# A change to a kernel

A Trainium2 kernel in Tile. Each change is traced through the code before it is run; then its result is given, and at the end why.

## The inputs

From the reference program:

~~~python
D_MODEL = 1024
BATCH = 1
SEQ = 256
DEPTH = 2
HEAD_DIM = 64
A_HEADS = 4
IDX_HEADS = 8
IDX_DIM = 64
DSA_TOPK_MAX = 256
DSA_IDX_SCALE = (IDX_HEADS ** -0.5) * (IDX_DIM ** -0.5)
B_HEADS = 4
MOBA_BLOCK = 256
MOBA_TOPK = 3
MOBA_Q_CHUNK = 64
C_HEADS = 8
Q_BLOCK = 128
D_FF = 2816
ROPE_THETA = 10000.0
RMS_EPS = 1e-6
A_WIDTH = A_HEADS * HEAD_DIM
B_WIDTH = B_HEADS * HEAD_DIM
C_WIDTH = C_HEADS * HEAD_DIM
MIX_WIDTH = A_WIDTH + B_WIDTH + C_WIDTH
IN_SIZES = (A_WIDTH, HEAD_DIM, HEAD_DIM, IDX_HEADS * IDX_DIM, IDX_DIM, IDX_HEADS,
            B_WIDTH, B_WIDTH, B_WIDTH,
            C_WIDTH, C_WIDTH, C_WIDTH, C_HEADS, C_WIDTH)
IN_WIDTH = sum(IN_SIZES)
kernel_name = "hybrid_dsa_moba_fox_macaron"
_drawn_inputs = setup_inputs
def setup_inputs(seed: int = 0) -> dict:
    key = jax.random.key(seed)
    ks = jax.random.split(key, 24)
    def w(k, shape, fan_in):
        return jax.random.normal(k, shape, jnp.float32) * (fan_in ** -0.5)
    def gain(k, shape):
        return 1.0 + 0.05 * jax.random.normal(k, shape, jnp.float32)
    return {
        "x": jax.random.normal(ks[0], (BATCH, SEQ, D_MODEL), jnp.float32),
        "ffn1_norm": gain(ks[1], (DEPTH, D_MODEL)),
        "ffn1_w_gate": w(ks[2], (DEPTH, D_MODEL, D_FF), D_MODEL),
        "ffn1_w_up": w(ks[3], (DEPTH, D_MODEL, D_FF), D_MODEL),
        "ffn1_w_down": w(ks[4], (DEPTH, D_FF, D_MODEL), D_FF),
        "mix_norm": gain(ks[5], (DEPTH, D_MODEL)),
        "w_in": w(ks[6], (DEPTH, D_MODEL, IN_WIDTH), D_MODEL),
        "forget_bias": jax.random.uniform(ks[7], (DEPTH, C_HEADS), jnp.float32, 1.0, 4.0),
        "a_q_norm": gain(ks[8], (DEPTH, HEAD_DIM)),
        "a_k_norm": gain(ks[9], (DEPTH, HEAD_DIM)),
        "b_q_norm": gain(ks[10], (DEPTH, HEAD_DIM)),
        "b_k_norm": gain(ks[11], (DEPTH, HEAD_DIM)),
        "c_q_norm": gain(ks[12], (DEPTH, HEAD_DIM)),
        "c_k_norm": gain(ks[13], (DEPTH, HEAD_DIM)),
        "w_out": w(ks[14], (DEPTH, MIX_WIDTH, D_MODEL), MIX_WIDTH),
        "ffn2_norm": gain(ks[15], (DEPTH, D_MODEL)),
        "ffn2_w_gate": w(ks[16], (DEPTH, D_MODEL, D_FF), D_MODEL),
        "ffn2_w_up": w(ks[17], (DEPTH, D_MODEL, D_FF), D_MODEL),
        "ffn2_w_down": w(ks[18], (DEPTH, D_FF, D_MODEL), D_FF),
    }
def setup_inputs(seed=0):
    import zlib
    import numpy as np
    out = dict(_drawn_inputs(seed))
    spreads = {}
    factors = {'a_q_norm': 6.051,
     'a_k_norm': 5.381,
     'b_q_norm': 6.539,
     'b_k_norm': 7.018,
     'c_q_norm': 6.051,
     'c_k_norm': 5.632}
    for name, (base, spread) in spreads.items():
        noise = np.random.default_rng([zlib.crc32(name.encode()), seed]).standard_normal(out[name].shape)
        drawn = base * np.exp(spread * noise) if base else spread * noise
        out[name] = __import__('jax').numpy.asarray(drawn.astype(out[name].dtype))
    for name, factor in factors.items():
        out[name] = (out[name] * factor).astype(out[name].dtype)
    return out
~~~

## The kernel

This version passes the check below. Parts that the changes do not touch are left out, as marked.

~~~python
import itertools
from contextlib import ExitStack
import numpy as np
import concourse.bass as bass
import concourse.tile as tile
from concourse import mybir
from concourse._compat import with_exitstack
F32 = mybir.dt.float32
F32R = mybir.dt.float32r
I32 = mybir.dt.int32
AF = mybir.ActivationFunctionType
ALU = mybir.AluOpType
AX = mybir.AxisListType
PSUM = bass.MemoryType.PSUM
P = 128
S = 256
D = 1024
KT = D // P
DFF = 2816
NF = DFF // P
DEPTH = 2
HD = 64
TOPK = 64
EPS = 1e-6
NEG = -1e30
IDX_SCALE = (8 ** -0.5) * (64 ** -0.5)
RSQRT_MAGIC = 1597463007.0 - (1 << 22) - (1 << 30)
RAW_BUFS = 5
SPLIT_BUFS = 8
HID_BUFS = 6
NC = DFF // 512
HELD = 6
OUT_TAIL = 3
AC_ORDER = """
# ... lines 35 to 39 left out
HALVES_AHEAD = 2
WARM = 6
BRIDGE = 3
B_TURN, A_ROPE, B_STEP, A_ROOT, A_TURN, SUMS_STEP, MASK_STEP = 18.5, 19.1, 20, 24, 26.8, 25.3, 28.4
CHUNKS = [
# ... lines 45 to 53 left out
OUT_ORDER = [2, 3, 0, 1, 4, 5, 6, 7]
class Weights:
    def __init__(self, tc, raw_pool, split_pool):
        self.nc = tc.nc
        self.raw_pool, self.split_pool = raw_pool, split_pool
        self.raws, self.units = [], []
        self.raw_tiles, self.split_tiles, self.srcs = {}, {}, {}
        self.left = []
        self.by_hand = 0
        self.n_dma = self.n_raw_done = self.n_split = self.n_low = self.n_used = 0
    def add_raw(self, shape, parts):
        self.raws.append((shape, parts))
        self.left.append(0)
        return len(self.raws) - 1
    def add_unit(self, raw, view, n, shape):
        self.units.append((raw, view, n, shape))
        self.left[raw] += 1
    def issue(self):
        while self.n_dma < len(self.raws) and self.n_dma < self.n_raw_done + RAW_BUFS:
            shape, parts = self.raws[self.n_dma]
            n = shape[0] * shape[1]
            t = self.raw_pool.tile([P, 2048], F32, name="raw", tag="raw")
            self.raw_tiles[self.n_dma] = t[:, :n].rearrange("p (a b) -> p a b", a=shape[0])
            if self.n_dma >= self.by_hand:
                for i in range(len(parts)):
                    self.load(self.n_dma, i)
            self.n_dma += 1
    def load(self, raw, i):
        at, src = self.raws[raw][1][i]
        self.nc.sync.dma_start(self.raw_tiles[raw][at], src)
    def pump(self, count=1, low=None):
        for _ in range(count):
            if self.n_split - self.n_used >= SPLIT_BUFS - 1:
                return
            if self.n_split < len(self.units):
                self.high()
            if self.n_low < self.n_split - (self.n_split < len(self.units)):
                self.low(low)
    def high_tiles(self):
        raw, view, n, shape = self.units[self.n_split]
        src = view(self.raw_tiles[raw])
        h = self.split_pool.tile([P, 1024], F32R, name="wh", tag="wh")
        l = self.split_pool.tile([P, 1024], F32R, name="wl", tag="wl")
        hv = h[:, :n].rearrange("p (a b) -> p a b", a=shape)
        lv = l[:, :n].rearrange("p (a b) -> p a b", a=shape)
        self.split_tiles[self.n_split] = (hv, lv)
        self.srcs[self.n_split] = src
        self.n_split += 1
        return src, hv, lv
    def high(self):
        src, hv, _ = self.high_tiles()
        self.nc.scalar.copy(hv, src)
    def low(self, engine=None):
        hv, lv = self.split_tiles[self.n_low]
        (engine or self.nc.vector).tensor_tensor(lv, self.srcs[self.n_low], hv.bitcast(F32), op=ALU.subtract)
        self.low_done()
    def low_done(self):
        del self.srcs[self.n_low]
        raw = self.units[self.n_low][0]
        self.n_low += 1
        self.left[raw] -= 1
        if self.left[raw] == 0:
            self.n_raw_done += 1
            self.issue()
    def take(self):
        while self.n_low <= self.n_used:
            self.low()
        r = self.split_tiles.pop(self.n_used)
        self.n_used += 1
        return r
@with_exitstack
def kernel_body(ctx: ExitStack, tc: tile.TileContext, x, ffn1_norm, ffn1_w_gate, ffn1_w_up, ffn1_w_down,
# ... lines 126 to 128 left out
    cp = ctx.enter_context(tc.tile_pool(name="cp", bufs=1))
    raw_pool = ctx.enter_context(tc.tile_pool(name="raw", bufs=RAW_BUFS))
    split_pool = ctx.enter_context(tc.tile_pool(name="split", bufs=SPLIT_BUFS))
    xp = ctx.enter_context(tc.tile_pool(name="xp", bufs=1))
    hp = ctx.enter_context(tc.tile_pool(name="hp", bufs=HID_BUFS))
    tp = ctx.enter_context(tc.tile_pool(name="tp", bufs=9))
    sm = ctx.enter_context(tc.tile_pool(name="sm", bufs=4))
    at = ctx.enter_context(tc.tile_pool(name="at", bufs=1))
    pp = ctx.enter_context(tc.tile_pool(name="pp", bufs=4))
    dram = ctx.enter_context(tc.tile_pool(name="dram", bufs=1, space=bass.MemoryType.DRAM))
    psum = ctx.enter_context(tc.tile_pool(name="psum", bufs=4, space=PSUM))
    ctx.enter_context(tc.manual_schedule())
    V, A, G, T = nc.vector, nc.scalar, nc.gpsimd, nc.tensor
    def bank(tag):
        return psum.tile([P, 512], F32, name="ps_" + tag, tag=tag)
    def tmp(n):
        return tp.tile([P, 512], F32, name="tmp", tag="tmp")[:, :n]
    trunk = xp.tile([P, 2, D], F32, name="trunk")
    cst = cp.tile([P, 512], F32, name="cst")
    ident = cp.tile([P, P], F32, name="ident")
    rows, more_rows = tmp(P)[:16], tmp(P)[:32]
    gT = cp.tile([P, 48], F32, name="gT")
    def load_gains(to, g, eng):
        eng.dma_start(to, g.rearrange("l (k p) -> (l k) p", p=P))
    def turn_gains():
        ps = bank("gu")
        T.transpose(ps[:, :16], rows, ident[:16, :16])
        V.tensor_copy(gT[:, 0:16], ps[:, :16])
    ones = cp.tile([P, P], F32, name="ones")
    G.memset(ones, 1.0)
    minus_half = cp.tile([P, 32], F32, name="minus_half")
# ... lines 160 to 162 left out
    def load_x(mp):
        cols = slice(256 * mp, 256 * mp + 256)
        nc.sync.dma_start(trunk[:, :, cols], x[0].rearrange("(t p) d -> p t d", p=P)[:, :, cols])
    load_x(0)
    load_gains(rows, ffn1_norm, nc.scalar)
    A.activation(tmp(P), ones, AF.Exp)
    def head_gains(l):
        gb = cp.tile([P, 6, HD], F32, name="gb", tag="gb")
        for i, g in enumerate((a_q_norm, a_k_norm, b_q_norm, b_k_norm, c_q_norm, c_k_norm)):
            nc.sync.dma_start(gb[:, i], bass.AP(tensor=g.tensor, offset=g.offset + l * HD, ap=[[0, P], [1, HD]]))
        return gb
    W = Weights(tc, raw_pool, split_pool)
    def add_ffn(wg, wu, wd, first=False):
        gsrc, usrc, dsrc = (w.rearrange("(k p) c -> p k c", p=P) for w in (wg, wu, wd))
        def units(r, us=(0, 1)):
            for i in us:
                W.add_unit(r, lambda r, i=i: r[:, 2 * i:2 * i + 2], D, 2)
        def chunk(c, hf, kind, cuts=(slice(0, 4),)):
            ks = slice(4 * hf, 4 * hf + 4)
            if c < NC:
                parts = [((gsrc if kind == "g" else usrc)[:, ks, 512 * c:512 * c + 512], 0)]
            else:
                parts = [(gsrc[:, ks, 512 * c:], 0), (usrc[:, ks, 512 * c:], 256)]
            return W.add_raw((4, 512), [(np.s_[:, k, o:o + v.shape[2]], v[:, k]) for k in cuts for v, o in parts])
        def downs(n):
            for _ in range(0, n, 2):
                k = done[0]
                done[0] += 2
                r = W.add_raw((2, D), [(np.s_[:], dsrc[:, k:k + 2, :])])
                for i in range(2):
                    W.add_unit(r, lambda r, i=i: r[:, i:i + 1, :], D, 1)
        done = [0]
        for c in range(NC):
            if first and c == 0:
                each = [slice(k, k + 1) for k in range(4)]
                r = [chunk(c, 0, kind, each) for kind in "gu"]
                for i in range(2):
                    for kind in range(2):
                        units(r[kind], (i,))
                for kind in "gu":
                    units(chunk(c, 1, kind, (slice(0, 2), slice(2, 4))))
                continue
            for hf in range(2):
                units(chunk(c, hf, "g"))
            units(chunk(c, 0, "u"))
            if c:
                downs(2 if c == NC - 1 else 4)
            units(chunk(c, 1, "u"))
        units(chunk(NC, 0, "gu"))
        downs(2)
        units(chunk(NC, 1, "gu"))
        downs(HELD)
    def add_mixer(wi, wo):
        isrc = wi.rearrange("(k p) c -> p k c", p=P)
        osrc = wo.rearrange("(k p) c -> p k c", p=P)
        for _, cols in CHUNKS:
            n = sum(c[1] for c in cols)
            for hf in range(2):
                r = W.add_raw((4, n), [(np.s_[:, :, o:o + w], isrc[:, 4 * hf:4 * hf + 4, c:c + w])
                                       for c, w, o in cols])
                for i in range(2):
                    W.add_unit(r, lambda r, i=i: r[:, 2 * i:2 * i + 2, :], 2 * n, 2)
        for j in range(0, 8, 2):
            k0 = OUT_ORDER[j]
            r = W.add_raw((2, D), [(np.s_[:], osrc[:, k0:k0 + 2, :])])
            for i in range(2):
                W.add_unit(r, lambda r, i=i: r[:, i:i + 1, :], D, 1)
    for l in range(DEPTH):
        add_ffn(ffn1_w_gate[l], ffn1_w_up[l], ffn1_w_down[l], l == 0)
        add_mixer(w_in[l], w_out[l])
        add_ffn(ffn2_w_gate[l], ffn2_w_up[l], ffn2_w_down[l])
    W.by_hand = 4
# ... lines 235 to 244 left out
    for m in range(2):
        W.load(2, m)
    load_gains(more_rows[0:16], mix_norm, nc.sync)
    load_gains(more_rows[16:32], ffn2_norm, nc.sync)
    for m in range(2):
        W.load(3, m)
    W.n_raw_done += RAW_BUFS - 4
    W.issue()
    fb = cp.tile([P, DEPTH, 8], F32, name="fb")
    def load_small():
        nc.sync.dma_start(cst, const)
        nc.sync.dma_start(fb, bass.AP(tensor=forget_bias.tensor, offset=forget_bias.offset,
                                      ap=[[0, P], [8, DEPTH], [1, 8]]))
    tri = cst[:, 0:128]
    future = cst[:, 128:256]
    cs = cst[:, 256:512].rearrange("p (t c) -> p t c", t=2)
    causal = cp.tile([P, 3 * P], F32, name="causal")
    cq = [at.tile([P, 8, HD], F32, name=f"cq{t}", tag=f"cq{t}") for t in range(2)]
    ck = [at.tile([P, 8, HD], F32, name=f"ck{t}", tag=f"ck{t}") for t in range(2)]
    va = [at.tile([P, 8, HD], F32, name=f"va{t}", tag=f"va{t}") for t in range(2)]
    vA = [at.tile([P, HD], F32, name=f"vA{t}", tag=f"vA{t}") for t in range(2)]
    vB = [at.tile([P, 4, HD], F32, name=f"vB{t}", tag=f"vB{t}") for t in range(2)]
    def mm(o, l, r, start, stop):
        T.matmul(o, l, r, start=start, stop=stop, skip_group_check=True)
    def mm3(o, lhs, rhs, start, stop):
        mm(o, lhs[0], rhs[0], start, False)
        mm(o, lhs[0], rhs[1], False, False)
        mm(o, lhs[1], rhs[0], False, stop)
    def rsqrt(dst, src, per, n, tag):
        y = sm.tile([P, 32], F32, name="y_" + tag, tag="y_" + tag, bufs=1)[:, :n]
        V.tensor_scalar(dst, src, per, EPS, op0=ALU.mult, op1=ALU.add)
        G.tensor_tensor(y, dst, minus_half[:, :n], op=ALU.pow)
        return y
    class Norm:
        def __init__(self, which, l):
            self.col = 16 * which + 8 * l
            self.x = xp.tile([P, KT, 2, S], F32R, name="xhl", tag="xhl")
            self.h, self.l = self.x[:, :, 0], self.x[:, :, 1]
            self.ss = sm.tile([P, 4], F32, name="ss4", tag="ss4")
        def high(self, m, src):
            A.activation(self.h[:, m], src, AF.Copy, scale=gT[:, self.col + m:self.col + m + 1])
        def low(self, m, src):
            V.scalar_tensor_tensor(self.l[:, m], src, gT[:, self.col + m:self.col + m + 1],
                                   self.h[:, m].bitcast(F32), op0=ALU.mult, op1=ALU.subtract)
        def turn(self, mp):
            ps = bank("acc").rearrange("p (m s) -> p m s", m=2)
            for t in range(2):
                for i in range(2):
                    T.transpose(ps[:, i, t * P:(t + 1) * P], trunk[:, t, (2 * mp + i) * P:(2 * mp + i + 1) * P], ident)
            return ps
        def half(self, c):
            ps = [self.turn(2 * c + i) for i in range(2)]
            srcs = [(4 * c + i, ps[i // 2][:, i % 2]) for i in range(4)]
            for m, src in srcs:
                self.high(m, src)
            for m, src in srcs:
                self.low(m, src)
            for t in range(2):
                self.squares(t, c)
        def squares(self, t, c):
            A.activation(tmp(512), trunk[:, t, 512 * c:512 * c + 512], AF.Square,
                         accum_out=self.ss[:, 2 * c + t:2 * c + t + 1])
        def sums(self):
            a = sm.tile([P, 2], F32, name="msq", tag="msq")
            V.tensor_tensor(a, self.ss[:, 0:2], self.ss[:, 2:4], op=ALU.add)
            self.r = rsqrt(a, a, 1.0 / D, 2, "n")
    def more_gains():
        ps = bank("acc")
        T.transpose(ps[:, :32], more_rows, ident[:32, :32])
        A.copy(gT[:, 16:48], ps[:, :32])
    def to_memory(tiles, n, name):
        sc = dram.tile([len(tiles) * P, 4, n * 32], F32, name=name, tag=name, bufs=2)
        for t, x in enumerate(tiles):
            o = tmp(n * P)
            V.transpose(o.rearrange("p (j b c) -> p b j c", j=4, b=n), x.rearrange("p (b j c) -> p b j c", b=n, j=4))
            nc.sync.dma_start(sc[t * P:(t + 1) * P], o.rearrange("p (j x) -> p j x", j=4))
        return sc
    def from_memory(sc, to, eng):
        for j in range(4):
            eng.dma_start(to[32 * j:32 * j + 32], sc[:, j].rearrange("(i r) x -> r i x", r=32))
    def tokens(o, q, hid, w, start, stop, cols=slice(0, 512)):
        t, c = q % 2, q // 2
        mm3(o, [h[:, t * P:(t + 1) * P] for h in hid], [v[:, 0, 512 * c + cols.start:512 * c + cols.stop] for v in w],
            start, stop)
    def residual(q, ps, factor, cols=slice(0, 512)):
        t, c = q % 2, q // 2
        d = trunk[:, t, 512 * c + cols.start:512 * c + cols.stop]
        V.scalar_tensor_tensor(d, ps, factor, d, op0=ALU.mult, op1=ALU.add)
        return d
    def ffn(norm, nxt, aside=None, first=False):
        hid, due, step = {}, [], [0]
        def after(n, fn):
            due.append((step[0] + n, fn))
        def stepped(pumps=2):
            step[0] += 1
            for x in [x for x in due if x[0] <= step[0]]:
                due.remove(x)
                x[1]()
            W.pump(pumps)
        def down(k):
            w = W.take()
            for q in range(4):
                tokens(acc[q], q, hid[k], w, k == 0, False)
            del hid[k]
            stepped()
        def finish(ks, early):
            ws = [(k, W.take()) for k in ks]
            dst = out[0].rearrange("(t p) d -> p t d", p=P)
            n = len(ks) - 2
            for q in range(3):
                for k, w in ws[:n]:
                    tokens(acc[q], q, hid[k], w, False, False)
                if q < len(early):
                    early[q]()
            for q in range(4):
                for c in ((0, 512),) if q < 3 else ((0, 256), (256, 512)):
                    c = slice(*c)
                    o = bank("gu")[:, :S] if c.start else acc[q][:, c]
                    if c.start:
                        residual(q, acc[q][:, c], 0.25, c)
                    for k, w in ws[n if q < 3 else 0:]:
                        tokens(o, q, hid[k], w, c.start > 0 and k == ks[0], k == ks[-1], c)
                    d = residual(q, o, 0.25, c)
                    at = 512 * (q // 2) + c.start
                    nc.sync.dma_start(dst[:, q % 2, at:at + c.stop - c.start], d)
        def part(ps, k, w, t):
            ts = slice(t * P, (t + 1) * P)
            mm3(ps[t], (norm.h[:, k, ts], norm.l[:, k, ts]), [v[:, k % 2] for v in w], k == 0, k == KT - 1)
        def unit(ps, u, between=None):
            w = W.take()
            for k in (2 * u, 2 * u + 1):
                for t in range(2):
                    part(ps, k, w, t)
                if between and k == 0:
                    between()
        def gate(ps, t, n):
            a = tmp(n)
            A.activation(a, ps[t][:, :n], AF.Tanh, scale=hr[:, t:t + 1])
            V.scalar_tensor_tensor(a, a, 1.0, ps[t][:, :n], op0=ALU.add, op1=ALU.mult)
            return a
        def up(a, u, t):
            V.scalar_tensor_tensor(a, u, r2[:, t:t + 1], a, op0=ALU.mult, op1=ALU.mult)
        def back(k0, n, sc):
            hT = at.tile([P, 8, 32 * n], F32, name="hT", tag="kT")
            from_memory(sc, hT, A)
            def split():
                for m in range(n):
                    x = hT[:, :, 32 * m:32 * m + 32]
                    hh = hp.tile([P, S], F32R, name="hh", tag="hh")
                    hl = hp.tile([P, S], F32R, name="hl", tag="hl")
                    by = lambda y: y.rearrange("p (a r) -> p a r", a=8)
                    A.copy(by(hh), x)
                    V.tensor_tensor(by(hl), x, by(hh).bitcast(F32), op=ALU.subtract)
                    hid[k0 + m] = (hh, hl)
            return split
        def opening():
            low = [W.high_tiles() for _ in range(4)]
            banks = [[bank("gu") for _ in range(2)] for _ in range(2)]
            def split(i, kk, high, E):
                src, h, l = low[i]
                high(h[:, kk], src[:, kk])
                E.tensor_tensor(l[:, kk], src[:, kk], h[:, kk].bitcast(F32), op=ALU.subtract)
            def products(i, k):
                _, h, l = low[2 * (k // 2) + i]
                for n, (x, w) in enumerate(((norm.h, h), (norm.l, h), (norm.h, l))):
                    for t in range(2):
                        mm(banks[i][t], x[:, k, t * P:(t + 1) * P], w[:, k % 2], k == 0 and n == 0, False)
            def turn(mp):
                ps = []
                for m in (2 * mp, 2 * mp + 1):
                    ps.append(bank("acc")[:, :S])
                    for t in range(2):
                        T.transpose(ps[-1][:, t * P:(t + 1) * P], trunk[:, t, m * P:(m + 1) * P], ident)
                return ps
            def parts(mp, ps):
                for i in range(2):
                    norm.high(2 * mp + i, ps[i])
                for i in range(2):
                    norm.low(2 * mp + i, ps[i])
            def squares(c):
                for t in range(2):
                    norm.squares(t, c)
# ... lines 427 to 429 left out
            for k in range(4):
                split(2 * (k // 2), k % 2, G.tensor_copy, V)
                split(2 * (k // 2) + 1, k % 2, A.copy, G)
                products(0, k)
                if k:
# ... lines 435 to 450 left out
        hr = sm.tile([P, 2], F32, name="hr", tag="hr")
        r2 = sm.tile([P, 2], F32, name="r2", tag="r2")
        def factors():
            V.tensor_scalar(hr, norm.r, 0.5, None, op0=ALU.mult)
            V.tensor_tensor(r2, norm.r, norm.r, op=ALU.mult)
        acc = None
        for c in range(NC):
            ps = g0 if first and c == 0 else [bank("gu") for _ in range(2)]
            for u in range(2 if first and c == 0 else 0, 4):
                unit(ps, u, None if c or first else lambda: norm.half(1))
                if c == 0 and u == 1:
                    norm.sums()
                if u < 3:
                    stepped()
            if c == 0:
                factors()
            a = [gate(ps, t, 512) for t in range(2)]
            stepped()
            ps = u0 if first and c == 0 else [bank("gu") for _ in range(2)]
            if first and c == 0:
                more_gains()
            for u in range(2 if first and c == 0 else 0, 4):
                unit(ps, u)
                if u < 3:
                    stepped()
                if u == 1 and c:
                    acc = acc or [bank("acc") for _ in range(4)]
                    for k in range(4 * c - 4, 4 * c - (2 if c == NC - 1 else 0)):
                        down(k)
            for t in range(2):
                up(a[t], ps[t], t)
            sc = to_memory(a, 4, "hd")
            stepped()
            def read(c=c, sc=sc):
                after(2, back(4 * c, 4, sc))
            after(2, read)
            if c == 0 and first:
                load_small()
            if c == 1 and aside:
                aside()
        ps = [bank("gu") for _ in range(2)]
        for u in range(2):
            unit(ps, u)
            stepped()
        for k in range(4 * NC - 6, 4 * NC - 4):
            down(k)
        ws = [W.take() for _ in range(2)]
        a = []
        for t in range(2):
            for k in range(4, KT):
                part(ps, k, ws[k // 2 - 2], t)
            a.append(gate(ps, t, S))
            up(a[t], ps[t][:, S:], t)
        sc = to_memory(a, 2, "hd2")
        stepped()
        stepped()
        ks = list(range(4 * NC - 4, NF))
        kept = []
        early = (lambda: kept.append(back(4 * NC, 2, sc)), lambda: kept[0]())
        return tail(acc, hid, ks, 0.25, nxt, None, early) if nxt else finish(ks, early)
    def tail(acc, rhs, ks, factor, make_norm, late=None, early=()):
        nxt = make_norm()
        ws = dict(zip(ks, [W.take() for _ in ks]))
        def part(q, some):
            for k in some:
                tokens(acc[q], q, rhs[k], ws[k], False, k == ks[-1])
        ahead = [0] * 4
        if late:
            part(0, ks[:2])
            part(1, ks[:1])
            late()
            part(1, ks[1:2])
            part(2, ks[:1])
            ahead = [2, 2, 1, 0]
        if early:
            ahead = [len(ks) - 2] * 3 + [0]
            for q in range(3):
                part(q, ks[:ahead[q]])
                if q < len(early):
                    early[q]()
        for q in range(4):
            part(q, ks[ahead[q]:])
            residual(q, acc[q], factor)
            if q == 2:
                nxt.half(0)
        W.pump()
        return nxt
    tab = at.tile([P, 4, 2, 2, HD], F32, name="tab")
    gc = at.tile([P, HD], F32, name="gc")
    gq = at.tile([P, HD], F32, name="gq")
# ... lines 541 to 553 left out
    eighth = cp.tile([P, HD], F32, name="eighth")
    G.memset(eighth, HD ** -0.5)
    def mixer(l, norm, nxt):
        side, count = [], itertools.count()
        step = [0]
        def at_step(n, fn):
            side.append((n, next(count), fn))
        def run_side():
            due = sorted(x for x in side if x[0] <= step[0])
            for x in due:
                x[2]()
            side[:] = [x for x in side if x[0] > step[0]]
        def heads(ap, n):
            return ap.rearrange("p (h d) -> p h d", h=n)
        def rope(x, ta, tb, E=G):
            n = x.shape[1]
            bc = lambda a: a[:, None, :].to_broadcast([P, n, a.shape[1]])
            b = tp.tile([P, S], F32, name="swapped", tag="swapped", bufs=2)
            b = heads(b[:, :n * HD], n)
            G.tensor_tensor(b[:, :, 0:32], x[:, :, 32:64], bc(tb[:, 0:32]), op=ALU.mult)
            G.tensor_tensor(b[:, :, 32:64], x[:, :, 0:32], bc(tb[:, 32:64]), op=ALU.mult)
            E.tensor_tensor(x, x, bc(ta), op=ALU.mult)
            E.tensor_tensor(x, x, b, op=ALU.add)
        def scale_heads(dst, x, rs):
            n = dst.shape[1]
            wide = x.to_broadcast([P, n, HD]) if x.shape[1] < n else x
            G.tensor_tensor(dst, wide, rs[:, :, None].to_broadcast([P, n, HD]), op=ALU.mult)
        def squares(ps, t, n):
            sq = tmp(64 * n)
            A.activation(sq, ps, AF.Square, scale=norm.r[:, t:t + 1])
            return heads(sq, n)
        def square_sums(ss, sq):
            V.tensor_reduce(ss, sq, axis=AX.X, op=ALU.add)
        def head_rs(ss, n, tag):
            return rsqrt(ss, ss, 1.0 / HD, n, tag)
        def minus(rs, n, tag):
            m = sm.tile([P, 32], F32, name="minus_" + tag, tag="minus_" + tag, bufs=1)[:, :n]
            G.tensor_scalar(m, rs, -1.0, None, op0=ALU.mult)
            return m
        def evac(dst, ps, t, scale=None):
            A.activation(dst, ps, AF.Copy, scale=norm.r[:, t:t + 1])
        def pairs_T(dst, xs):
            n = dst.shape[1]
            for j in range(0, n, 2):
                m = min(2, n - j)
                ps = bank("acc")
                for i in range(m):
                    for t in range(2):
                        T.transpose(ps[:, i * S + t * P:i * S + (t + 1) * P],
                                    xs[t][:, (j + i) * P:(j + i + 1) * P], ident)
                A.copy(dst[:, j:j + m], ps[:, :m * S].rearrange("p (h s) -> p h s", h=m))
        def products(bs, cols, q, k, start):
            for e, b in enumerate(bs):
                rows_ = slice(HD * e, HD * (e + 1))
                mm(b[:, cols], q[rows_], k[rows_], start, True)
        st = {}
        def post_iq(ps):
            rot = [[hp.tile([P, S], F32, name="iqr", tag="hl") for _ in range(2)] for t in range(2)]
            for t in range(2):
                for jj in range(2):
                    evac(rot[t][jj], ps[t][:, jj * S:(jj + 1) * S], t)
                    rope(heads(rot[t][jj], 4), cs[:, t, 0:64], cs[:, t, 64:128], V)
            def turn_iq(jj):
                if jj == 0:
                    st["iqT"] = at.tile([P, 4, S], F32, name="iqT", tag="kT")
                pairs_T(st["iqT"][:, 2 * jj:2 * jj + 2], [rot[t][jj] for t in range(2)])
            for jj in range(2):
                at_step(8 + jj, lambda jj=jj: turn_iq(jj))
        def post_ib(ps):
            ss = sm.tile([P, 2, 4], F32, name="ssbq", tag="ss")
            st["iw"] = at.tile([P, 2, 8], F32, name="iw", tag="iw")
            lf = at.tile([P, 2, 8], F32, name="lf", tag="lf")
            la = at.tile([P, 2, 8], F32, name="la", tag="la")
            small = [at.tile([P, 80], F32, name=f"ix{t}", tag=f"ix{t}") for t in range(2)]
            rot = [hp.tile([P, S], F32, name="bqr", tag="hl") for _ in range(2)]
            ikd = [at.tile([P, 2, HD], F32, name=f"ikd{t}", tag=f"kd{t}") for t in range(2)]
# ... lines 630 to 639 left out
            for t in range(2):
                evac(rot[t], ps[t][:, 72:328], t)
                sq.append(squares(ps[t][:, 72:328], t, 4))
                rope(heads(rot[t], 4), tab[:, 2, 0, t], tab[:, 2, 1, t])
            def bq_norm():
                for t in range(2):
                    square_sums(ss[:, t], sq[t])
                st["rb"] = minus(head_rs(ss.rearrange("p t h -> p (t h)"), 8, "bq"), 8, "b")
            at_step(10.6, bq_norm)
            def bq_turn():
                st["bqT"] = at.tile([P, 2, S], F32, name="bqT", tag="qs")
                pairs_T(st["bqT"], rot)
            at_step(B_TURN, bq_turn)
            def log_sigmoid():
                A.activation(la, lf, AF.Abs)
                A.activation(la, la, AF.Exp, scale=-1.0)
                A.activation(la, la, AF.Ln, bias=1.0)
                A.activation(small[0][:, 0:1], ones[:, 0:1], AF.Exp)
# ... lines 658 to 660 left out
            st["ikT"] = at.tile([P, 1, S], F32, name="ikT", tag="ikT")
# ... lines 662 to 680 left out
            def index_begin():
                st["score"] = [at.tile([P, P * (t + 1)], F32, name=f"score{t}", tag=f"score{t}") for t in range(2)]
                st["cmask"] = [causal[:, 0:P], causal[:, P:]]
# ... lines 684 to 686 left out
            def topk():
                m8 = [sm.tile([P, 8], F32, name="m8", tag="m8") for t in range(2)]
                for t in range(2):
                    V.max(out=m8[t], in_=st["score"][t])
                for t in range(2):
                    V.match_replace(out=st["score"][t], in_to_replace=m8[t], in_values=st["score"][t],
                                    imm_value=-3e38)
            def amask():
                am = at.tile([P, 3 * P], F32, name="amask", tag="amask")
                V.tensor_scalar(am[:, P:2 * P], st["score"][1][:, 0:P], -2e38, None, op0=ALU.is_gt)
                for t in range(2):
                    V.scalar_tensor_tensor(am[:, 2 * t * P:(2 * t + 1) * P], st["score"][t][:, t * P:(t + 1) * P],
                                           -2e38, future, op0=ALU.is_gt, op1=ALU.max)
                V.tensor_scalar(am, am, NEG, None, op0=ALU.mult)
                st["amask"] = am
# ... lines 702 to 704 left out
            def cumsum():
                b = bank("acc")
                mm(b[:, 0:16], tri, lf.rearrange("p t h -> p (t h)"), True, False)
                mm(b[:, 8:16], ones, lf[:, 0], False, True)
                st["nf"] = at.tile([P, 16], F32, name="nf", tag="nf")
                A.activation(st["nf"], b[:, 0:16], AF.Copy, scale=-1.0)
            def forget_rows():
                b = bank("acc")
                for t in range(2):
                    T.transpose(b[:8, t * P:(t + 1) * P], st["nf"][:, 8 * t:8 * t + 8], ident)
                fT = at.tile([8, 3 * P], F32, name="fT", tag="fT")
                A.copy(fT[:, 0:P], b[:8, 0:P])
                A.copy(fT[:, P:3 * P], b[:8, :S])
                st["fd"] = dram.tile([8, 3 * P], F32, name="fd", tag="fd")
                A.dma_start(st["fd"], fT)
            def mask_tiles():
                m = at.tile([P, 4, 3 * P], F32, name="fmask", tag="kT")
                g = at.tile([P, 2, 3 * P], F32, name="gmask", tag="gmask")
                st["fmask"] = [m[:, 0:2], m[:, 2:4], g]
                spread(m, 0)
                spread(g, 4)
# ... lines 726 to 728 left out
        def spread(m, h):
            rows_ = st["fd"][h:h + m.shape[1]]
            A.dma_start(m, bass.AP(tensor=rows_.tensor, offset=rows_.offset, ap=[[0, P]] + list(rows_.ap)))
        def add_causal(j):
            m = st["fmask"][j].rearrange("p h (b c) -> p h b c", b=3)[:, :, 0:3:2]
            both = causal.rearrange("p (b c) -> p b c", b=3)[:, None, 0:3:2].to_broadcast([P, 2, 2, P])
            G.tensor_tensor(m, m, both, op=ALU.add)
        def post_a(ps):
            ss = sm.tile([P, 2, 5], F32, name="ssa", tag="ss")
            rot = [hp.tile([P, S], F32, name="aqr", tag="hl") for _ in range(2)]
            ak = [at.tile([P, 1, HD], F32, name=f"ak{t}", tag=f"ak{t}") for t in range(2)]
            akd = [at.tile([P, 2, HD], F32, name=f"akd{t}", tag=f"kd{t}") for t in range(2)]
# ... lines 741 to 746 left out
            def a_rope(t):
                rope(heads(rot[t], 4), tab[:, 0, 0, t], tab[:, 0, 1, t])
                rope(ak[t], tab[:, 1, 0, t], tab[:, 1, 1, t])
            for t in range(2):
                at_step(A_ROPE + t, lambda t=t: a_rope(t))
            def a_norm():
                for t in range(2):
                    square_sums(ss[:, t], sq[t])
                rs = head_rs(ss.rearrange("p t h -> p (t h)"), 10, "a")
                for t in range(2):
                    scale_heads(akd[t], ak[t], rs[:, 5 * t + 4:5 * t + 5])
                st["ra"] = minus(rs, 10, "a")
            at_step(A_ROOT, a_norm)
            def a_turn():
                st["aqT"] = at.tile([P, 2, S], F32, name="aqT", tag="qs")
                st["akT"] = at.tile([P, 1, S], F32, name="akT", tag="ikT")
                pairs_T(st["aqT"], rot)
                pairs_T(st["akT"], [d.rearrange("p a b -> p (a b)") for d in akd])
            at_step(A_TURN, a_turn)
        def post_b(ps):
            ss = sm.tile([P, 2, 4], F32, name="ssbk", tag="ss")
            rot = [hp.tile([P, S], F32, name="bkr", tag="hl") for _ in range(2)]
# ... lines 769 to 774 left out
            def bk_norm():
                for t in range(2):
                    square_sums(ss[:, t], sq[t])
                rs = head_rs(ss.rearrange("p t h -> p (t h)"), 8, "bk")
                for t in range(2):
                    x = heads(rot[t], 4)
                    scale_heads(x, x, rs[:, 4 * t:4 * t + 4])
            def bk_turn():
                st["bkT"] = at.tile([P, 2, S], F32, name="bkT", tag="kT")
                pairs_T(st["bkT"], rot)
            at_step(14.8, bk_norm)
            at_step(B_TURN, bk_turn)
            def qk_b(kind, h):
                return st["bqT"][:, h // 2], st["bkT"][:, h // 2]
            run_heads([("B", h) for h in range(4)], qk_b, lambda: bank("acc"), lambda i, fn: at_step(B_STEP + i, fn))
        c_ss = at.tile([P, 2, 2, 8], F32, name="c_ss", tag="c_ss")
        def c_sums(i, dst, ps, when):
            sq = []
            for t in range(2):
                evac(dst[t], heads(ps[t], 8), t)
                sq.append(squares(ps[t], t, 8))
            def sums():
                for t in range(2):
                    square_sums(c_ss[:, i, t], sq[t])
            at_step(when, sums)
        def post_ck(ps):
            c_sums(0, ck, ps, 21)
        def post_cq(ps):
            c_sums(1, cq, ps, 25)
            for t in range(2):
                q = cq[t]
                G.tensor_tensor(q, q, gc[:, None, :].to_broadcast([P, 8, HD]), op=ALU.mult)
            def c_norm():
                rs = head_rs(c_ss.rearrange("p i t h -> p (i t h)"), 32, "c")
                for t in range(2):
                    for i, d in enumerate((ck, cq)):
                        x = d[t]
                        scale_heads(x, x, rs[:, 16 * i + 8 * t:16 * i + 8 * t + 8])
            at_step(25.7, c_norm)
        hr = sm.tile([P, 2], F32, name="hr", tag="hr")
        at_step(22.3, lambda: V.tensor_scalar(hr, norm.r, 0.5, None, op0=ALU.mult))
        def post_cv(ps):
            for t in range(2):
                A.activation(va[t], heads(ps[t], 8), AF.Copy, scale=hr[:, t:t + 1])
        def post_cg(ps):
            spare = xp.tile([P, 4096], F32, name="spare", tag="xhl")
            st["cT"] = spare[:, :2048].rearrange("p (h c s) -> p h c s", h=4, c=2)
            st["sg"] = spare[:, 2048:3072].rearrange("p (i m r) -> p i m r", i=8, m=4)
            st["fmask"].append(spare[:, 3072:3840].rearrange("p (h c) -> p h c", h=2))
            st["gate"] = [tmp(512) for _ in range(2)]
            for t in range(2):
                A.activation(st["gate"][t], ps[t], AF.Tanh, scale=hr[:, t:t + 1])
            spread(st["fmask"][3], 6)
            st["add"] = add_causal
        def run_heads(hs, qk, take, emit=None):
            pj, pt, op, sums, bs = {}, {}, {}, {}, {}
            def scores(i):
                kind, h = hs[i]
                if h % 2:
                    return
                q, k = qk(kind, h)
                bs[i], bs[i + 1] = take(), take()
                for cols, qs, ks in ((slice(0, P), slice(0, P), slice(0, P)),
                                     (slice(P, 3 * P), slice(P, S), slice(0, S))):
                    products((bs[i], bs[i + 1]), cols, q[:, qs], k[:, ks], cols.start == 0)
            def masks(i):
# ... lines 841 to 844 left out
                nm = sm.tile([P, 2], F32, name="nm", tag="nm")
# ... lines 846 to 853 left out
            def exps(i):
                s, nm = pj[i]
                p = pp.tile([P, 3 * P], F32, name="p", tag="p")
                sums[i] = sm.tile([P, 2], F32, name="sums", tag="ri")
                for t, c in enumerate((slice(0, P), slice(P, 3 * P))):
                    A.activation(p[:, c], s[:, c], AF.Exp, bias=nm[:, t:t + 1], scale=-1.0,
                                 accum_out=sums[i][:, t:t + 1])
                pj[i] = p
            def divide(i, act=False):
                p, r = pj[i], sums.pop(i)
                V.reciprocal(r, r)
                for t, c in enumerate((slice(0, P), slice(P, 3 * P))):
                    if act:
                        A.activation(p[:, c], p[:, c], AF.Copy, scale=r[:, t:t + 1])
                    else:
                        V.tensor_scalar(p[:, c], p[:, c], r[:, t:t + 1], None, op0=ALU.mult)
            def flip(i, copy=A.copy):
                b = take()
                for j in range(3):
                    T.transpose(b[:, j * P:(j + 1) * P], pj[i][:, j * P:(j + 1) * P], ident)
                d = pp.tile([P, 3 * P], F32, name="pT", tag="pT")
                copy(d, b[:, :3 * P])
                pt[i] = d[:, :2 * P], d[:, 2 * P:]
                del pj[i]
            def flip_pair(i):
                d = tab.rearrange("p a b t d -> p (a b t d)")[:, :6 * P]
                blocks([pj.pop(2 * i + e) for e in range(2)], 3, "pd", d.rearrange("p (i x) -> p i x", i=8))
                d = d.rearrange("p (e i b c) -> p e i b c", e=2, i=4, b=3)
                for e in range(2):
                    x = d[:, e].rearrange("p i b c -> p b i c")
                    pt[2 * i + e] = x[:, 0:2], x[:, 2]
            def values(i):
                kind, h = hs[i]
                if i % 2 == 0:
                    return
                b = op[i // 2] = take()[:, :S]
                ds = [pt.pop(i - 1), pt.pop(i)]
                for t in range(2):
                    qs = slice(t * P, S)
                    for j, d in enumerate(ds):
                        v = vA[t] if kind == "A" else (vB if kind == "B" else va)[t][:, h - 1 + j]
                        mm(b[HD * j:HD * (j + 1), qs], v, d[t], t == 0, t == 1)
            def outT(i):
# ... lines 897 to 899 left out
                if kind == "C":
                    o = pp.tile([P, S], F32, name="o", tag="o", bufs=2)
# ... lines 902 to 904 left out
                if k < 6:
                    hh = hp.tile([P, S], F32R, name="oh", tag="hh")
                    hl = hp.tile([P, S], F32R, name="ol", tag="hl")
                else:
                    both = tp.tile([P, 512], F32R, name="ohl", tag="tmp")
# ... lines 910 to 912 left out
                def low():
                    V.tensor_tensor(hl, b, hh.bitcast(F32), op=ALU.subtract)
# ... lines 915 to 917 left out
            for fn, whens in ((scores, (-0.9, -0.9, -0.1, -0.1)), (masks, (-0.2, -0.8, 1.9, 1.5)),
                              (exps, (1.65, -0.65, 2.5, 2.9)), (divide, (2.4, 2, 3.1, 4.3)),
                              (flip, (4.1, 4.7, 5.8, 5.3)), (values, (6.7, 6.7, 6.4, 6.4)), (outT, (9.7, 7.8))):
                for i, when in enumerate(whens):
                    emit(when, (lambda i=i: outT(i)()) if fn is outT else lambda fn=fn, i=i: fn(i))
        oT = {}
        posts = dict(iq=post_iq, ib=post_ib, a=post_a, b=post_b, ck=post_ck, cq=post_cq, cv=post_cv, cg=post_cg)
        for name, cols in CHUNKS:
            n = sum(c[1] for c in cols)
            ps = [bank("gu") for _ in range(2)]
            for u in range(4):
                w = W.take()
# ... lines 930 to 940 left out
                run_side()
                W.pump(2 if name == "iq" else 1)
            posts[name](ps)
        while side:
# ... lines 945 to 947 left out
        def out_halves():
            todo = [(j, 0) for j in range(HALVES_AHEAD)] + [(j, 1) for j in range(HALVES_AHEAD)]
            todo += [(j, hf) for j in range(HALVES_AHEAD, 8 - OUT_TAIL) for hf in range(2)]
            w = {}
            for j, hf in todo:
                if hf == 0:
                    w[j] = W.take()
                for q in (2 * hf, 2 * hf + 1):
                    tokens(acc[q], q, oT[OUT_ORDER[j]], w[j], j == 0, False)
                    yield
# ... lines 958 to 960 left out
        def take():
            i = given.pop(0)
            if i >= 4:
                return acc[i - 2]
            if i not in banks:
                banks[i] = bank("gu")
            return banks[i]
        def c_T(j, copy):
            b = take()
            for c, src in enumerate((cq, ck)):
                for t in range(2):
                    T.transpose(b[:, c * S + t * P:c * S + (t + 1) * P], src[t][:, 2 * j:2 * j + 2], ident)
            copy(cT[:, j], b.rearrange("p (c s) -> p c s", c=2))
        def blocks(tiles, n, name, to):
            from_memory(to_memory(tiles, n, name), to, nc.sync)
        def turn_gate(_):
            blocks(st["gate"], 4, "gd", st["sg"].rearrange("p i m r -> p i (m r)"))
        def qk_ac(kind, h):
            if kind == "A":
                return st["aqT"][:, h // 2], st["akT"][:, 0]
            return cT[:, h // 2, 0], cT[:, h // 2, 1]
        hs = [("A", h) for h in range(4)] + [("C", h) for h in range(8)]
        scores, masks, exps, divide, flip, flip_pair, values, outT = run_heads(hs, qk_ac, take)
        run = dict(q=lambda i: next(halves), w=lambda i: W.pump(), m=masks, e=exps, d=divide, D=lambda i: divide(i, True),
                   T=flip_pair, t=turn_gate,
                   s=lambda i: scores(2 * i), f=flip, F=lambda i: flip(i, V.tensor_copy),
                   g=lambda i: c_T(i, A.copy), G=lambda i: c_T(i, V.tensor_copy),
                   v=lambda i: values(2 * i + 1),
                   o=lambda i: outT(i)(), a=st["add"])
        for word in AC_ORDER:
            name, _, where = word.partition(".")
            given.extend(int(c) for c in where)
            run[name[0]](int(name[1:] or 0))
        banks.clear()
        return tail(acc, oT, OUT_ORDER[8 - OUT_TAIL:], 1.0, nxt, lambda: outT(len(hs) // 2 - 1)())
    def before_mixer(l):
        if l == 0:
            V.memset(causal[:, P:2 * P], 0.0)
            for t in range(2):
                V.tensor_scalar(causal[:, 2 * t * P:(2 * t + 1) * P], future, NEG, None, op0=ALU.mult)
        mixer_tables(l)
    warm = bank("gu")
    def warm_up(n, begin=False):
        for i in range(n):
            mm(warm[:, :P], ones, ones, begin and i == 0, i == n - 1)
# ... lines 1006 to 1008 left out
    for l in range(DEPTH):
        norm = ffn(norm, lambda: Norm(1, l), lambda: before_mixer(l), l == 0)
        norm = mixer(l, norm, lambda: Norm(2, l))
        norm = ffn(norm, (lambda: Norm(0, l + 1)) if l + 1 < DEPTH else None)
_INS = ["x", "ffn1_norm", "ffn1_w_gate", "ffn1_w_up", "ffn1_w_down", "mix_norm", "w_in", "forget_bias",
        "a_q_norm", "a_k_norm", "b_q_norm", "b_k_norm", "c_q_norm", "c_k_norm", "w_out",
        "ffn2_norm", "ffn2_w_gate", "ffn2_w_up", "ffn2_w_down"]
def _constants(np):
    inv = (1.0 / np.power(10000.0, np.arange(0, HD, 2, dtype=np.float64) / HD)).astype(np.float32)
    ang = np.arange(S, dtype=np.float32)[:, None] * inv[None, :]
    c, s = np.cos(ang), np.sin(ang)
    rot = np.concatenate([c, c, -s, s], axis=1).astype(np.float32).reshape(2, P, P)
    i = np.arange(P)
    return np.ascontiguousarray(np.concatenate(
        [i[:, None] <= i[None, :], i[None, :] > i[:, None], rot[0], rot[1]], axis=1), dtype=np.float32)
def kernel(**inputs):
# ... lines 1025 to 1029 left out
    for name in _INS + ["const"]:
        a = _constants(np) if name == "const" else np.ascontiguousarray(inputs[name])
        arrays[f"in_{name}_dram"] = a
        args.append(nc.dram_tensor(f"in_{name}_dram", a.shape, mybir.dt.from_np(a.dtype),
                                   kind="ExternalInput").ap())
    args.append(nc.dram_tensor("out_0_dram", (1, S, D), F32, kind="ExternalOutput").ap())
# ... lines 1036 to 1040 left out
~~~

## The check

Each version is built for the chip and then run in the instruction-level simulator with its race detector on. The run must end, and the outputs must be finite and agree with the reference within bounds. A version can fail by a data race, a semaphore race, a deadlock, NaN or inf, wrong values, a read of memory that it has not written, or a refusal by the build. The simulator fills memory that was never written with NaN and refuses most reads of bytes that still belong to an earlier tile. Tile gives a tile its slot at its first write; tiles of one tag take their slots in the order in which the code first writes them, while other ready work may be reordered; a deadlock over slots is found when the kernel is built.

## Change 1, to the kernel above

~~~diff
--- before.py
+++ after.py
@@ -208,9 +208,9 @@
             if c:
                 downs(2 if c == NC - 1 else 4)
             units(chunk(c, 1, "u"))
-        units(chunk(NC, 0, "gu"))
+        for hf in range(2):
+            units(chunk(NC, hf, "gu"))
         downs(2)
-        units(chunk(NC, 1, "gu"))
         downs(HELD)
     def add_mixer(wi, wo):
         isrc = wi.rearrange("(k p) c -> p k c", p=P)
@@ -312,13 +312,12 @@
         ps = bank("acc")
         T.transpose(ps[:, :32], more_rows, ident[:32, :32])
         A.copy(gT[:, 16:48], ps[:, :32])
-    def to_memory(tiles, n, name):
-        sc = dram.tile([len(tiles) * P, 4, n * 32], F32, name=name, tag=name, bufs=2)
-        for t, x in enumerate(tiles):
-            o = tmp(n * P)
-            V.transpose(o.rearrange("p (j b c) -> p b j c", j=4, b=n), x.rearrange("p (b j c) -> p b j c", b=n, j=4))
-            nc.sync.dma_start(sc[t * P:(t + 1) * P], o.rearrange("p (j x) -> p j x", j=4))
-        return sc
+    def memory(n, name):
+        return dram.tile([2 * P, 4, n * 32], F32, name=name, tag=name, bufs=2)
+    def to_memory(sc, t, x, n):
+        o = tmp(n * P)
+        V.transpose(o.rearrange("p (j b c) -> p b j c", j=4, b=n), x.rearrange("p (b j c) -> p b j c", b=n, j=4))
+        nc.sync.dma_start(sc[t * P:(t + 1) * P], o.rearrange("p (j x) -> p j x", j=4))
     def from_memory(sc, to, eng):
         for j in range(4):
             eng.dma_start(to[32 * j:32 * j + 32], sc[:, j].rearrange("(i r) x -> r i x", r=32))
@@ -477,9 +476,10 @@
                     acc = acc or [bank("acc") for _ in range(4)]
                     for k in range(4 * c - 4, 4 * c - (2 if c == NC - 1 else 0)):
                         down(k)
+            sc = memory(4, "hd")
             for t in range(2):
                 up(a[t], ps[t], t)
-            sc = to_memory(a, 4, "hd")
+                to_memory(sc, t, a[t], 4)
             stepped()
             def read(c=c, sc=sc):
                 after(2, back(4 * c, 4, sc))
@@ -492,21 +492,22 @@
         for u in range(2):
             unit(ps, u)
             stepped()
-        for k in range(4 * NC - 6, 4 * NC - 4):
-            down(k)
         ws = [W.take() for _ in range(2)]
-        a = []
         for t in range(2):
             for k in range(4, KT):
                 part(ps, k, ws[k // 2 - 2], t)
-            a.append(gate(ps, t, S))
-            up(a[t], ps[t][:, S:], t)
-        sc = to_memory(a, 2, "hd2")
+        sc = memory(2, "hd2")
+        for t in range(2):
+            a = gate(ps, t, S)
+            up(a, ps[t][:, S:], t)
+            to_memory(sc, t, a, 2)
         stepped()
         stepped()
+        for k in range(4 * NC - 6, 4 * NC - 4):
+            down(k)
         ks = list(range(4 * NC - 4, NF))
-        kept = []
-        early = (lambda: kept.append(back(4 * NC, 2, sc)), lambda: kept[0]())
+        split = back(4 * NC, 2, sc)
+        early = (split,)
         return tail(acc, hid, ks, 0.25, nxt, None, early) if nxt else finish(ks, early)
     def tail(acc, rhs, ks, factor, make_norm, late=None, early=()):
         nxt = make_norm()
@@ -523,6 +524,7 @@
             part(2, ks[:1])
             ahead = [2, 2, 1, 0]
         if early:
+            W.pump()
             ahead = [len(ks) - 2] * 3 + [0]
             for q in range(3):
                 part(q, ks[:ahead[q]])
@@ -972,7 +974,10 @@
                     T.transpose(b[:, c * S + t * P:c * S + (t + 1) * P], src[t][:, 2 * j:2 * j + 2], ident)
             copy(cT[:, j], b.rearrange("p (c s) -> p c s", c=2))
         def blocks(tiles, n, name, to):
-            from_memory(to_memory(tiles, n, name), to, nc.sync)
+            sc = memory(n, name)
+            for t, x in enumerate(tiles):
+                to_memory(sc, t, x, n)
+            from_memory(sc, to, nc.sync)
         def turn_gate(_):
             blocks(st["gate"], 4, "gd", st["sg"].rearrange("p i m r -> p i (m r)"))
         def qk_ac(kind, h):
~~~

### Trace

1. The hunks, in order.
- a. `add_ffn`: both "gu" halves of chunk NC now come before `downs(2)`. This touches the unit order and tags "raw", "wh", "wl".
- b. `to_memory` is split into `memory` (DRAM tile `[2 * P, 4, n * 32]`) and a per-tile `to_memory`. This touches tags "tmp", "hd", "hd2", "gd", "pd".
- c. Chunk loop: `up` and `to_memory` interleave per t.
- d. End of `ffn`: `down(14)` and `down(15)` move behind the last gate. `back(20, 2, sc)` is called at once and `early = (split,)`. This touches `due`, `step`, `hid`, "kT", "hh", "hl" and the "acc" banks.
- e. `tail`: one added `W.pump()` after the six takes.
- f. `blocks` uses the new pair.

2. Does the take order match hunk a? NC = 5, NF = 22. New unit order after chunk 4: gu0a, gu0b, gu1a, gu1b, down 14, down 15, then down 16..21 (`HELD` = 6). The takes are two `unit`, `ws` of two, `down(14)`, `down(15)`, then `ks` = 16..21. The two lists agree.

3. Is the DRAM shape right for every caller? `len(tiles)` was 2 for `a`, for `st["gate"]` and for the pair in `flip_pair`, so `2 * P` is unchanged. Rows `t * P:(t + 1) * P` are written for t = 0, 1 before `from_memory`. In hunk c each transpose follows the `up` of its own tile on VectorE, a read-after-write that Tile tracks.

4. Does every `take` find its high part issued? `take` only runs `low()`, which reads `split_tiles[n_low]`. `pump` stops at a lead of 7.
- Chunk 4 has 13 `pump` trips of 2 against 10 takes, so the lead is at the cap on leaving it.
- Two units with `stepped` refill it to 7. `ws` takes it to 5 and two `stepped` restore 7. Each `down` refills.
- The six takes leave a lead of 1, and the added pump makes it 2.
- The next `ffn` or mixer therefore has its units.

5. Do the "wh"/"wl" slots suffice with the added pump? SPLIT_BUFS = 8. Let U be the count used before the six takes.
- Allocated so far are units up to U+6. The pump writes the high part of U+7, which takes the slot of U-1, that is down 15.
- All readers of U-1 are already issued, so U..U+7 fill exactly eight slots.
- `low` then handles U+6, whose "wl" slot was that of U-2, also finished.
- The closing `W.pump()` writes U+8 into the slot of U after all `part` calls.
- No cycle comes from this hunk.

6. When do the delayed callbacks fire? Let s be `step` after the last `stepped()` of chunk 4.
- `after(2, read)` is due at s+2, the `stepped` after the second `unit`. It calls `back(16, 4, sc)`, which allocates hT16 (tag "kT", pool `at`, `bufs=1`) and issues four DMAs on ScalarE's queue. Its `split` is due at s+4.
- Before the change, `down(14)` gave s+3 and `down(15)` gave s+4, so split16 came after both.
- Now the two bare `stepped()` give s+3 and s+4, so split16 is issued before `down(14)` and `down(15)`.

7. How many "hh" tiles are live? HID_BUFS = 6.
- hid 12..15 were split in chunk 4. `range(4 * c - 4, 4 * c - 2)` consumed 12 and 13.
- At s+4, 14 and 15 are live, and split16 writes 16..19. That is six tiles for six slots.
- The four new ones need slots whose readers are already issued: those of 10, 11, 12 and 13 under rotation, or any free ones otherwise.
- "hl" counts the same. The mixer's "hl" tiles are finished by then. It fits exactly.

8. Is hT20 safe? `back(20, 2, sc)` now runs after `down(15)`. It needs the single "kT" slot, released after the reads of hT16 in split16, which were issued at s+4.
- The slots that those reads wait for are free by step 7.
- The DMA triggers on ScalarE's queue also wait for the "hd2" stores on the sync queue, which follow `V.transpose`, issued earlier.
- Weight loads on the sync queue wait for raw slots freed by earlier `high`/`low` work. The gate `n_dma < n_raw_done + RAW_BUFS` holds that, because units finish in raw order.

9. Can split20 get its slots? It runs as `early[0]` after `part(0, ks[:4])`.
- hid 20 and 21 need two slots. 16..19 stay live through q = 3. 14 and 15 are released by their `down` matmuls, issued earlier on TensorE.
- TensorE reaches them without waiting on split20, so the wait resolves.
- The first readers of `rhs[20]` come in the later `for q in range(4)` loop, after `hid[20]` is set.
- With `len(early)` = 1, `q < len(early)` calls only index 0, in both `tail` and `finish`.

10. Is hT20 written where it is read? It has shape `[P, 8, 64]`. The four DMAs cover partitions `32 * j:32 * j + 32` with all 8 × 64 elements, from `sc[:, j]` of 256 rows. `split` reads columns 0:32 and 32:64, all of them covered.

11. Is the accumulation intact?
- `acc[q]` still receives k = 0..21 in ascending order, with `start` only at `k == 0`. The Trainium skill, "PSUM — Partial Sum Buffer", states that matmuls start and complete in program order, and that a start clears the written bits of its own bank only.
- The "gu" parts start at `k == 0` in their own two banks.
- All `part` calls for t = 0, 1 now precede the gates. Each gate reads bank `ps[t]` after its `k == KT - 1` matmul, a dependency that Tile orders.
- `Norm.turn` asks for "acc" banks at `q == 2`, after residuals 0..2, which no hunk moves.

12. Do "tmp" slots overflow? There are nine.
- Chunk loop: a0, a1, o0, o1, the same order as before.
- End: a0, o0, a1, o1. Each is short-lived, and its readers are issued right after.
- `more_rows` is consumed in chunk 0.
- `blocks` emits the same instruction sequence as before, so the mixer's slot order is unchanged.

13. Neighbours and legality. No new operand kind appears. The added pump puts one `scalar.copy` ahead of split20's `A.copy`, and it waits only on down 15 and its raw load. `xhl` for the next `Norm` is first written in `half(0)`, after the last `part` that reads the old one. SBUF shapes are unchanged.

14. One effect reaches omitted lines. After `ffn1` the mixer starts with a lead one higher, and its loop and `AC_ORDER` are partly left out. The cap in `pump` still limits the lead to 7. A pump in the mixer while held weights are live (`out_halves` holds up to two, `tail` three) could reach further. The mixer's 32 steps each pump at least once per take, with 2 during "iq", so the lead reaches the cap there either way. The later state is the same.

15. Weighing. No fault was found on the printed lines. The riskiest new access is split16 writing four "hh"/"hl" tiles while 14 and 15 are live. `HID_BUFS = 6` closes it exactly, together with the bound `4 * c - (2 if c == NC - 1 else 0)`. Next is the added pump, closed by `SPLIT_BUFS = 8` and the slot of down 15. If the version fails, a slot deadlock at build time is the likeliest way. The forecast is a pass.

Verdict before the run: it passes the check (chance of passing: 85 in 100).

### Result

The version passed the check.

## Why change 1 passed

A near version deadlocked:

~~~text
DeadlockException: Deadlock detected!
Tile wh_1539 (needed by I-1541, InstTensorCopy from kernel.py::105) is waiting for a slot of tag 'wh' (without tag= or offset=, a tile's tag is its name) of pool 'split' (bufs=8); all of that tag's slots are held by wh_1385, wh_1405, wh_1426, wh_1445, wh_1477, wh_1523, wh_1527, wh_1535.
Tile raw_1702 (needed by I-1703, InstDMACopy from kernel.py::83) is waiting for a slot of tag 'raw' (without tag= or offset=, a tile's tag is its name) of pool 'raw' (bufs=5); all of that tag's slots are held by raw_1389, raw_1430, raw_1481, raw_1531, raw_1543.
[cut]
~~~

From that version to this one (the hunks that bear on the fault; 5 others are left out):

~~~diff
--- before.py
+++ after.py
@@ -524,5 +525,5 @@
             ahead = [2, 2, 1, 0]
         if early:
-            W.pump(2)
+            W.pump()
             ahead = [len(ks) - 2] * 3 + [0]
             for q in range(3):
~~~

The tightest place is the pump added in `tail`, after `ws = dict(zip(ks, [W.take() for _ in ks]))` and before any matmul of `part` is issued. The rule comes from the code. `pump` returns at `n_split - n_used >= SPLIT_BUFS - 1`, and `take` raises `n_used` before the unit's readers are issued.

With U the first of the six held units, U..U+6 are allocated and the lead drops from 7 to 1. Tag "wh" has 8 slots, so one more high part fits: U+7, in the slot left by `down(15)`. `W.pump()` issues exactly that one.

The near version has `W.pump(2)`. The cap lets the second trip through at a lead of 2, and it asks for a ninth "wh" tile while eight are held. The message shows a "wh" tile waiting with all eight of that tag's slots in pool 'split' held. The six held units are released only by `part` matmuls, traced after that write, and `tc.manual_schedule()` fixes each engine's own order. The message is cut and does not name the cycle, but the printed code gives one. The waiting write is line 105, the `scalar.copy` in `high`. The `A.copy` of `split` for hid 20 is queued behind it on ScalarE, and TensorE needs `rhs[20]` at q = 0 before it reaches the last readers of U at q = 3. The waiting "raw" tile likely follows, since raw slots are freed by the high and low work.

The build found that deadlock, so no program resulted. The pass is a simulator result; a chip run was not run.

The trace in hindsight. Step 5 decided it: U..U+7 fill exactly eight slots, and the near version's second pump trip is the ninth. Step 15 ranked this risk second, behind "hh"/"hl"; the pass settles both.

Step 4 is false in "13 `pump` trips of 2 against 10 takes". Chunk 4 has 10 `stepped` calls (3 + 1 + 3 + 2 in `down` + 1), so 20 trips against 10 takes. The lead still ends at 7.

Step 11 is false for `finish`: there columns 256:512 of q = 3 take k = 16..21 in a "gu" bank with `start` at `k == ks[0]`, not in `acc[3]`; no hunk alters that. Step 12 counts only the printed uses of "tmp"; the left-out lines cannot be checked. Step 14 rested on the left-out mixer loop and `AC_ORDER`, and its "reaches the cap there either way" does not follow from the printed lines: the four "iq" steps gain one each, from 2 to 6 before the change and from 3 to 7 after it. Step 7's slot rotation was a guess.

To carry over. When a prefetch call is added after several units are taken and before their readers are issued, and those readers need work that is queued behind the prefetch's write, count the taken units as live: held units plus lead plus new tiles must not exceed the tag's `bufs`. A cap that counts takes does not guard this.
